# Value projection of the shared K/V layer rewritten as a seven-product block scheme, with weight sums staged through DRAM and the key and query-input schedule reordered around it

A Trainium2 kernel in Tile, reviewed for correctness before it was run.

## The reference

~~~python
import math
import jax, jax.numpy as jnp
from jax import lax
import numpy as np
D_MODEL = 1024
BATCH = 1
SEQ = 512
DEPTH = 2
HEAD_DIM = 64
A_GROUPS = ((128, 1), (512, 4), (2048, 16))
A_HEADS_PER_GROUP = 4
A_HEADS = A_HEADS_PER_GROUP * len(A_GROUPS)
A_WIDTH = A_HEADS * HEAD_DIM
B_HEADS = D_MODEL // HEAD_DIM
B_WIDTH = B_HEADS * HEAD_DIM
N_A = DEPTH // 2
N_B = DEPTH - N_A
D_FF = 2816
CONV_W = 3
ROPE_DIM = HEAD_DIM // 4
ROPE_THETA = 500000.0
BLK = 128
EPS = 1e-6
NEG = -1e30
kernel_name = "yoco_dilated_fox_convffn_trunk"
def rms_norm(x, g):
    x32 = x.astype(jnp.float32)
    y = x32 * lax.rsqrt(jnp.mean(x32 * x32, axis=-1, keepdims=True) + EPS)
    return (y * g.astype(jnp.float32)).astype(x.dtype)
def rope_tables(T):
    pos = jnp.arange(T, dtype=jnp.float32)
    inv = ROPE_THETA ** (-jnp.arange(0, ROPE_DIM, 2, dtype=jnp.float32) / ROPE_DIM)
    ang = pos[:, None] * inv[None, :]
    return jnp.cos(ang), jnp.sin(ang)
def apply_rope(t, cos, sin):
    half = ROPE_DIM // 2
    c = cos[None, :, None, :].astype(t.dtype)
    s = sin[None, :, None, :].astype(t.dtype)
    x1 = t[..., :half]
    x2 = t[..., half:ROPE_DIM]
    return jnp.concatenate([x1 * c - x2 * s, x2 * c + x1 * s, t[..., ROPE_DIM:]], axis=-1)
def banded_attention(q, k, v, n_back):
    N, L, H, D = q.shape
    nb = L // BLK
    qb = q.reshape(N, nb, BLK, H, D)
    kb = k.reshape(N, nb, BLK, H, D)
    vb = v.reshape(N, nb, BLK, H, D)
    def with_prev(t):
        prev = jnp.pad(t[:, :-1], ((0, 0), (1, 0), (0, 0), (0, 0), (0, 0)))
        return jnp.concatenate([prev, t], axis=2)
    kc, vc = with_prev(kb), with_prev(vb)
    s = jnp.einsum('nbqhd,nbkhd->nbhqk', qb, kc).astype(jnp.float32) * (D ** -0.5)
    rel = (jnp.arange(BLK)[:, None] + BLK) - jnp.arange(2 * BLK)[None, :]
    band = (rel >= 0) & (rel <= n_back)
    has_prev = (jnp.arange(nb)[:, None, None] > 0) | (jnp.arange(2 * BLK)[None, None, :] >= BLK)
    mask = band[None] & has_prev
    s = jnp.where(mask[None, :, None], s, NEG)
    m = jnp.max(s, axis=-1, keepdims=True)
    p = jnp.exp(s - m)
    l = jnp.sum(p, axis=-1, keepdims=True)
    o = jnp.einsum('nbhqk,nbkhd->nbqhd', (p / l).astype(v.dtype), vc)
    lse = (m + jnp.log(l))[..., 0]
    return o.reshape(N, L, H, D), lse.transpose(0, 1, 3, 2).reshape(N, L, H)
def dilated_mixer(xn, w_qkv, w_o, cos, sin):
    B, T, _ = xn.shape
    qkv = xn @ w_qkv
    q, k, v = jnp.split(qkv, 3, axis=-1)
    q = apply_rope(q.reshape(B, T, A_HEADS, HEAD_DIM), cos, sin)
    k = apply_rope(k.reshape(B, T, A_HEADS, HEAD_DIM), cos, sin)
    v = v.reshape(B, T, A_HEADS, HEAD_DIM)
    G = A_HEADS_PER_GROUP
    outs, lses = [], []
    for g, (window, r) in enumerate(A_GROUPS):
        L = T // r
        Lp = -(-L // BLK) * BLK
        def gather(t):
            t = t[:, :, g * G:(g + 1) * G].reshape(B, L, r, G, HEAD_DIM)
            t = t.transpose(0, 2, 1, 3, 4).reshape(B * r, L, G, HEAD_DIM)
            return jnp.pad(t, ((0, 0), (0, Lp - L), (0, 0), (0, 0)))
        o, lse = banded_attention(gather(q), gather(k), gather(v), window // r)
        o = o[:, :L].reshape(B, r, L, G, HEAD_DIM).transpose(0, 2, 1, 3, 4).reshape(B, T, G, HEAD_DIM)
        lse = lse[:, :L].reshape(B, r, L, G).transpose(0, 2, 1, 3).reshape(B, T, G)
        outs.append(o)
        lses.append(lse)
    alpha = jax.nn.softmax(jnp.stack(lses, axis=0), axis=0)
    o = jnp.concatenate([outs[g] * alpha[g][..., None].astype(outs[g].dtype)
                         for g in range(len(A_GROUPS))], axis=2)
    return o.reshape(B, T, A_WIDTH) @ w_o
def fox_mixer(xn, w_q, w_o, k, v, c):
    B, T, _ = xn.shape
    q = (xn @ w_q).reshape(B, T, B_HEADS, HEAD_DIM)
    c_t = c.transpose(0, 2, 1)
    scale = HEAD_DIM ** -0.5
    outs = []
    for i in range(T // BLK):
        q0, q1 = i * BLK, (i + 1) * BLK
        s = jnp.einsum('bqhd,bkhd->bhqk', q[:, q0:q1], k[:, :q1]).astype(jnp.float32) * scale
        s = s + (c_t[:, :, q0:q1, None] - c_t[:, :, None, :q1])
        causal = jnp.arange(q0, q1)[:, None] >= jnp.arange(q1)[None, :]
        s = jnp.where(causal, s, NEG)
        p = jax.nn.softmax(s, axis=-1).astype(v.dtype)
        outs.append(jnp.einsum('bhqk,bkhd->bqhd', p, v[:, :q1]))
    o = jnp.concatenate(outs, axis=1)
    return o.reshape(B, T, B_WIDTH) @ w_o
def conv_ffn(xn, w_up, cw, cb, w_down):
    a = xn @ w_up
    T = a.shape[1]
    ap = jnp.pad(a, ((0, 0), (CONV_W - 1, 0), (0, 0)))
    a = sum(ap[:, j:j + T] * cw[j] for j in range(CONV_W)) + cb
    gate, val = jnp.split(a, 2, axis=-1)
    return (jax.nn.gelu(gate, approximate=True) * val) @ w_down
def setup_inputs(seed: int = 0) -> dict:
    key = jax.random.key(seed)
    ks = jax.random.split(key, 14)
    def nrm(k, shape, fan_in):
        return jax.random.normal(k, shape, jnp.float32) * fan_in ** -0.5
    return {
        "x": jax.random.normal(ks[0], (BATCH, SEQ, D_MODEL), jnp.float32),
        "norm_gains": 1.0 + 0.05 * jax.random.normal(ks[1], (DEPTH, 4, D_MODEL), jnp.float32),
        "w_qkv_a": nrm(ks[2], (N_A, D_MODEL, 3 * A_WIDTH), D_MODEL),
        "w_o_a": nrm(ks[3], (N_A, A_WIDTH, D_MODEL), A_WIDTH),
        "w_q_b": nrm(ks[4], (N_B, D_MODEL, B_WIDTH), D_MODEL),
        "w_o_b": nrm(ks[5], (N_B, B_WIDTH, D_MODEL), B_WIDTH),
        "kv_norm": 1.0 + 0.05 * jax.random.normal(ks[6], (D_MODEL,), jnp.float32),
        "w_kvf": nrm(ks[7], (D_MODEL, 2 * B_WIDTH + B_HEADS), D_MODEL),
        "b_f": 3.0 + 0.5 * jax.random.normal(ks[8], (B_HEADS,), jnp.float32),
        "w_up": nrm(ks[9], (DEPTH, D_MODEL, 2 * D_FF), D_MODEL),
        "conv_w": nrm(ks[10], (DEPTH, CONV_W, 2 * D_FF), CONV_W),
        "conv_b": 0.01 * jax.random.normal(ks[11], (DEPTH, 2 * D_FF), jnp.float32),
        "w_down": nrm(ks[12], (DEPTH, D_FF, D_MODEL), D_FF),
    }
def reference(x, norm_gains, w_qkv_a, w_o_a, w_q_b, w_o_b, kv_norm, w_kvf, b_f,
              w_up, conv_w, conv_b, w_down):
    B, T, _ = x.shape
    cos, sin = rope_tables(T)
    h = x
    k_sh = v_sh = c_sh = None
    for l in range(DEPTH):
        g = norm_gains[l]
        if l < N_A:
            mix = dilated_mixer(rms_norm(h, g[0]), w_qkv_a[l], w_o_a[l], cos, sin)
        else:
            if l == N_A:
                kvf = rms_norm(h, kv_norm) @ w_kvf
                k_sh = kvf[..., :B_WIDTH].reshape(B, T, B_HEADS, HEAD_DIM)
                v_sh = kvf[..., B_WIDTH:2 * B_WIDTH].reshape(B, T, B_HEADS, HEAD_DIM)
                log_f = jax.nn.log_sigmoid((kvf[..., 2 * B_WIDTH:] + b_f).astype(jnp.float32))
                c_sh = jnp.cumsum(log_f, axis=1)
            j = l - N_A
            mix = fox_mixer(rms_norm(h, g[0]), w_q_b[j], w_o_b[j], k_sh, v_sh, c_sh)
        h = h + rms_norm(mix, g[1])
        f = conv_ffn(rms_norm(h, g[2]), w_up[l], conv_w[l], conv_b[l], w_down[l])
        h = h + rms_norm(f, g[3])
    return h
_drawn_inputs = setup_inputs
def setup_inputs(seed=0):
    import zlib
    import numpy as np
    out = dict(_drawn_inputs(seed))
    spreads = {}
    factors = {'conv_b': 4.734}
    for name, (base, spread) in spreads.items():
        noise = np.random.default_rng([zlib.crc32(name.encode()), seed]).standard_normal(out[name].shape)
        drawn = base * np.exp(spread * noise) if base else spread * noise
        out[name] = __import__('jax').numpy.asarray(drawn.astype(out[name].dtype))
    for name, factor in factors.items():
        out[name] = (out[name] * factor).astype(out[name].dtype)
    return out
~~~

## The kernel before

This version passed the check below.

Parts that the change does not touch are left out, as marked.

~~~python
from contextlib import ExitStack
from itertools import chain
import concourse.bass as bass
import concourse.tile as tile
from concourse import mybir
from concourse.masks import make_identity
from concourse._compat import with_exitstack
F32 = mybir.dt.float32
F32R = mybir.dt.float32r
BF16 = mybir.dt.bfloat16
AF = mybir.ActivationFunctionType
ALU = mybir.AluOpType
D = 1024
T = 512
NB = 4
KD = D // 128
HD = 64
DFF = 2816
NF = DFF // 128
EPS = 1e-6
NEG = -1e30
BIG = 3.0e38
PAIRS = range(2, 10)
ND = NF // 2
LAST = 3
class Weights:
    def __init__(self, nc, new_raw, new_pair, pieces):
        self.nc, self.new_raw, self.new_pair, self.pieces = nc, new_raw, new_pair, pieces
        self.ahead, self.ahead_dma = 4, 2
# ... lines 30 to 32 left out
    def load(self, n):
        while self.n_dma < min(n, len(self.pieces)):
# ... lines 35 to 38 left out
            self.n_dma += 1
    def high(self, minus=False, copy=None):
        if self.n_split < len(self.pieces):
            self.load(self.n_split + 1 + self.ahead_dma)
# ... lines 43 to 53 left out
    def minus(self):
        raw, pair = self.half_done[-1]
        self.nc.scalar.activation(pair[:, 1], raw, AF.Copy, scale=-1.0)
    def low(self):
        if self.half_done:
            raw, pair = self.half_done.pop()
# ... lines 60 to 68 left out
            self.n_split += 1
    def take(self, k):
        self.load(self.n_split + k + self.ahead_dma)
        raws = [self.raw.pop(self.n_split + i) for i in range(k)]
        self.n_split += k
        return raws
    def low_added(self):
        if self.half_done:
# ... lines 77 to 79 left out
            self.n_split += 1
    def high_added(self):
        self.high(True)
        self.low_added()
    def split(self, n):
        while self.n_split < min(n, len(self.pieces)):
            self.high()
            self.low()
    def get(self):
        self.n_get += 1
        self.split(self.n_get + self.ahead - 1)
        return self.ready.pop(self.n_get - 1)
@with_exitstack
def trunk_kernel(ctx, tc, x, norm_gains, w_qkv_a, w_o_a, w_q_b, w_o_b, kv_norm, w_kvf, b_f,
                 w_up, conv_w, conv_b, w_down, rope, out):
    nc = tc.nc
    act, dve, pool, pe, sp = nc.scalar, nc.vector, nc.gpsimd, nc.tensor, nc.sync
    cst = ctx.enter_context(tc.tile_pool(name="cst", bufs=1))
    p8 = ctx.enter_context(tc.tile_pool(name="p8", bufs=16))
    p4 = ctx.enter_context(tc.tile_pool(name="p4", bufs=10))
    p2 = ctx.enter_context(tc.tile_pool(name="p2", bufs=8))
    sml = ctx.enter_context(tc.tile_pool(name="sml", bufs=6))
    psp = ctx.enter_context(tc.tile_pool(name="psp", bufs=8, space=bass.MemoryType.PSUM))
    def t8(shape, dt=F32, name="t8"):
        return p8.tile(shape, dt, tag="t8", name=name)
    def t4(shape, dt=F32, name="t4"):
        return p4.tile(shape, dt, tag="t4", name=name)
    def t2(shape, dt=F32, name="t2"):
        return p2.tile(shape, dt, tag="t2", name=name)
    def bank(shape, name="bank"):
        return psp.tile(shape, F32, tag="ps", name=name)
    def small(n, name):
        return sml.tile([128, n], F32, tag=name, name=name)
    xv, outv = x[0], out[0]
    def cols(w, k0, nk, c0, nc_):
        return w[k0 * 128:(k0 + nk) * 128, c0:c0 + nc_].rearrange("(k p) c -> p k c", p=128)
    wqkv = w_qkv_a[0]
    pieces = []
    def add(f):
        pieces.append(f)
    for g in range(3):
        for s in range(4):
# ... lines 122 to 126 left out
        if g == 0:
            for s in range(2):
                add(lambda raw, s=s: [(raw.rearrange("p (k c) -> p k c", k=4),
                                       cols(wqkv, 4 * s, 4, 1536, 256))])
    for s in range(4):
        add(lambda raw, s=s: [(raw.rearrange("p (k c) -> p k c", k=2), cols(wqkv, 2 * s, 2, 1792, 512))])
    def add_rows(w, chunks):
        for kc in chunks:
            add(lambda raw, kc=kc: [(raw, w[kc * 128:(kc + 1) * 128, :])])
    def add_cols(w, c):
        add(lambda raw, c=c: [(raw.rearrange("p (k c) -> p k c", k=8), cols(w, 0, 8, c, 128))])
    dT = [tc.dram_tile([ND, 128, 2048], F32, name=f"dT{l}") for l in range(2)]
    def add_ffn(l):
        for c in range(NF):
            if c // 2 not in PAIRS:
                add_cols(w_up[l], c * 128)
                add_cols(w_up[l], DFF + c * 128)
            elif c % 2 == 0:
                for c0, k0 in ((0, 0), (DFF, 0), (DFF, 4), (0, 4)):
                    add(lambda raw, c=c0 + c * 128, k0=k0: [(raw.rearrange("p (k c) -> p k c", k=4),
                                                             cols(w_up[l], k0, 4, c, 256))])
        for j in range(ND):
            add(lambda raw, j=j: [(raw[:, 0:512], w_down[l][j * 256:j * 256 + 128, 0:512]),
                                  (raw[:, 512:1024], dT[l][j, :, 0:512])])
            add(lambda raw, j=j: [(raw, dT[l][j, :, 512:1536])])
        add_rows(w_down[l], range(1, NF, 2))
    add_rows(w_o_a[0], range(6))
    add_ffn(0)
    for hf in range(2):
        for s in range(4):
            add(lambda raw, hf=hf, s=s: [(raw.rearrange("p (k c) -> p k c", k=2),
                                          cols(w_kvf, 2 * s, 2, 1024 + hf * 512, 512))])
            if hf == 1 and s == 0:
                add_cols(w_q_b[0], 0)
        if hf == 0:
            for c in range(8):
                add_cols(w_kvf, c * 128)
    for c in range(1, 8):
        add_cols(w_q_b[0], c * 128)
    add_rows(w_o_b[0], range(8))
    add_ffn(1)
    early = []
    def new_raw(n):
        if n >= 6:
            return t4([128, 1024], name="wraw")
        if n % 2 == 0:
            early.append(t8([128, 2, 1024], name="wearly"))
        return early[-1][:, n % 2]
    W = Weights(nc, new_raw, lambda: t8([128, 2, 1024], F32R, name="w"), pieces)
    ctx.enter_context(tc.manual_schedule())
    h = cst.tile([128, NB, D], F32, name="h")
    def load_x(i, *blocks):
        s = slice(i * 512, (i + 1) * 512)
        for b in blocks:
            sp.dma_start(h[:, b, s], xv[b * 128:(b + 1) * 128, s])
    def load_gain(src, name):
        t = t4([128, D], name=name)
        sp.dma_start(t, bass.AP(tensor=src.tensor, offset=src.offset, ap=[[0, 128], [1, D]]))
        return t
    eps_t = cst.tile([128, 1], F32, name="eps_t")
    dve.memset(eps_t, EPS)
    load_x(0, 0)
    g_row = sml.tile([8, 128], F32, tag="grow", name="g_row", bufs=1)
    act.dma_start(g_row, norm_gains[0, 0].rearrange("(k p) -> k p", p=128))
    zero = t2([128, 512], BF16, name="zero")
    dve.memset(zero, 0.0)
    warm = bank([128, 512], name="warm")
    def warm_up(n):
        for i in range(n):
            pe.matmul(warm, zero[:, 0:128], zero, start=True, stop=True)
    W.load(1)
    load_x(0, 1)
    rt4 = t4([128, 4, 256], name="rope")
    rp = rt4[:, 0].rearrange("p (b c) -> p b c", c=32)
    act.activation(sml.tile([128, 1], F32, tag="sd", name="warm"), eps_t, AF.Sqrt)
    ident = cst.tile([128, 128], F32, name="ident")
# ... lines 203 to 206 left out
    gcol0 = sml.tile([128, 8], F32, tag="gcol0", name="gcol0", bufs=1)
# ... lines 208 to 216 left out
    mask0 = cst.tile([128, 256], F32, name="mask0")
    mask2 = cst.tile([128, 128], F32, name="mask2")
    pool.memset(mask0, 0.0)
    pool.affine_select(mask0[:, 0:128], mask0[:, 0:128], pattern=[[1, 128]], compare_op=ALU.is_ge,
                       fill=NEG, base=0, channel_multiplier=-1)
    pool.affine_select(mask0[:, 128:256], mask0[:, 128:256], pattern=[[-1, 128]], compare_op=ALU.is_ge,
                       fill=NEG, base=0, channel_multiplier=1)
    same = cst.tile([128, 4], F32, name="same")
    pool.tensor_copy(h[:, 2, 0:1], h[:, 0, 0:1])
    load_x(0, 2, 3)
    pool.tensor_copy(early[0][:, 1, 0:1], h[:, 1, 0:1])
    W.load(2)
    load_x(1, 0, 1)
# ... lines 230 to 232 left out
    W.load(4)
    def mm3(o, ah, al, bh, bl, first, last, shared=False):
        pe.matmul(o, ah, bh, start=first, stop=False, skip_group_check=shared)
        pe.matmul(o, ah, bl, start=False, stop=False, skip_group_check=shared)
# ... lines 237 to 268 left out
    class Mix:
        def __init__(self, gain):
            self.gain, self.st = gain, {}
        def half(self, b, n, hf, o):
            self.part(b, n, o, H2[hf], n == 1)
        def part(self, b, n, o, s, last):
            if n == 0:
                self.st[b] = (small(2, "ss"), t4([128, D], name="mix"), small(1, "sd"), small(1, "vr"))
# ... lines 277 to 285 left out
            dve.tensor_tensor(m[:, s], o, self.gain[:, s], ALU.mult)
        def add(self, b, parts=(slice(0, D),), done=None):
            _, m, sd, _ = self.st.pop(b)
            r = small(1, "rs")
# ... lines 290 to 294 left out
    def new_xT(name):
        hi = [t8([128, 4, T], F32R, name=f"{name}h{i}") for i in range(2)]
        lo = [t8([128, 4, T], F32R, name=f"{name}l{i}") for i in range(2)]
        return hi, lo
    def transpose_in(b, xn, xT, between=None):
        pts = []
        for i in range(2):
# ... lines 302 to 306 left out
        for i, pt in enumerate(pts):
# ... lines 308 to 311 left out
            dve.tensor_tensor(lo[:, :, s], pt, hi[:, :, s].bitcast(F32), ALU.subtract)
    def xs(xT, kc, s):
        return xT[0][kc // 4][:, kc % 4, s], xT[1][kc // 4][:, kc % 4, s]
    def feat_mm(w, xT, o, s):
        wh, wl = (t.rearrange("p (k c) -> p k c", k=8) for t in w)
        for kc in range(KD):
            bh, bl = xs(xT, kc, s)
            mm3(o[:, s], wh[:, kc, :], wl[:, kc, :], bh, bl, kc == 0, kc == KD - 1)
    ALL, LO, HI = slice(0, 512), slice(0, 256), slice(256, 512)
    class Proj:
# ... lines 322 to 324 left out
        def weight(self, kc):
            while len(self.w) <= kc:
                self.w[len(self.w)] = W.get()
            return self.w[kc]
        def step(self, kc, b, hf):
            ah, al = self.get_act(kc)
            w = self.weight(kc)
# ... lines 332 to 335 left out
        def both(self, kc, b):
            if (kc, b) not in self.done:
                self.done.add((kc, b))
                for hf in range(2):
                    self.step(kc, b, hf)
        def finish(self, bd, ahead, hook=None):
            n = self.KC - self.R
            if hook is None:
# ... lines 344 to 347 left out
            else:
                self.weight(n - 1)
                for b in range(NB):
                    if b == 2:
                        hook()
                    for kc in range(n):
                        self.both(kc, b)
            for b in range(NB):
                for hf in range(2):
                    for i in range(self.R):
                        if b == 0 and hf == 0:
                            W.ahead = ahead + self.R - i
                        self.step(n + i, b, hf)
                    bd.half(b, hf, hf, self.banks[b, hf])
            W.ahead = 4
    class Boundary:
        order = (0, 1, 2, 3)
        narrow = False
        def __init__(self, gain_mix, gain_next, name):
            self.mix, self.gain_next, self.name = Mix(gain_mix), gain_next, name
            self.xn, self.r = {}, {}
            self.xT = None
        def half(self, i, n, hf, o):
            b = self.order[i]
            self.mix.half(b, n, hf, o)
            if n == 0:
                if i >= 2:
                    self.transpose(self.order[i - 2])
                if i >= 1:
                    self.norm(self.order[i - 1])
            elif i == 3:
                self.mix.add(b, H2)
            else:
                self.mix.add(b)
        def norm(self, b):
            self.r[b] = (rstd_halves if b == self.order[3] else rstd_h)(b)
            self.xn[b] = normed(b, self.r[b], by_half(self.gain_next))
        def transpose(self, b):
            if self.xT is None:
                self.xT = new_xT(self.name)
            transpose_in(b, self.xn.pop(b), self.xT)
    class SharedBoundary(Boundary):
        order = (2, 3, 0, 1)
        def __init__(self, gain_mix, gains, name):
            super().__init__(gain_mix, None, name)
            self.gains = gains
        def half(self, i, n, hf, o):
            b = self.order[i]
            self.mix.half(b, n, hf, o)
            if (i, n) == (3, 0):
                self.transpose(self.order[1], lambda: self.norm(self.order[2]))
            elif n == 0 and i >= 1:
                self.norm(self.order[i - 1])
            if n == 1:
                self.mix.add(b)
            if (i, n) == (2, 1):
                self.transpose(self.order[0])
        def norm(self, b):
            self.r[b] = rstd_h(b)
            self.xn[b] = xn = t4([128, D], name="xn")
            dve.tensor_scalar(xn, h[:, b, :], self.r[b], None, ALU.mult)
        def transpose(self, b, later=None):
            if self.xT is None:
                self.xT = new_xT(self.name)
                self.nT = [t8([128, 4, T], name=f"nT{i}") for i in range(2)]
            xn, s = self.xn.pop(b), slice(b * 128, b * 128 + 128)
            pts, xfs = [], []
            for i in range(2):
                pt = bank([128, 4, 128], name="xt_ps")
                for k in range(4):
                    pe.transpose(pt[:, k, :], xn[:, (4 * i + k) * 128:(4 * i + k + 1) * 128], ident)
                xf = t2([128, 4, 128], name="xf")
                dve.tensor_tensor(xf, pt, self.gains[:, 4 * i:4 * i + 4, None].to_broadcast([128, 4, 128]), ALU.mult)
                pts.append(pt)
                xfs.append(xf)
            for i, xf in enumerate(xfs):
                hi, lo = self.xT[0][i][:, :, s], self.xT[1][i][:, :, s]
                act.copy(hi, xf)
                dve.tensor_tensor(lo, xf, hi.bitcast(F32), ALU.subtract)
            if later is not None:
                later()
            for i, pt in enumerate(pts):
                act.copy(self.nT[i][:, :, s], pt)
        def second(self, xT, kc):
            n, g = self.nT[kc // 4][:, kc % 4, :], self.gains[:, 8 + kc:9 + kc]
            hi, lo = xs(xT, kc, ALL)
            act.activation(hi, n, AF.Identity, scale=g)
            dve.scalar_tensor_tensor(lo, n, g, hi.bitcast(F32), ALU.mult, ALU.subtract)
    class Final:
        order = (2, 3, 0, 1)
        narrow = True
        def __init__(self, gain_mix):
            self.mix = Mix(gain_mix)
        def out(self, b, parts=H2):
            self.mix.add(b, parts, lambda s: sp.dma_start(outv[b * 128:(b + 1) * 128, s], h[:, b, s]))
        def half(self, i, n, hf, o):
            self.mix.half(self.order[i], n, hf, o)
            if n and i < 2:
                self.out(self.order[i])
        def part(self, b, n, o, c0):
            self.mix.part(b, n, o, slice(c0, c0 + o.shape[-1]), n == 2)
            if n == 0:
                self.out(self.order[2])
            if n == 2:
                self.out(b, (slice(0, 256), slice(256, 640), slice(640, D)))
    def first_products(bd, n):
        bd.norm(3)
        outs = [bank([128, T], name="first") for _ in range(n)]
        ws = []
        for i, o in enumerate(outs):
            if i == 1:
                W.ahead -= 1
            ws.append(W.get())
            feat_mm(ws[i], bd.xT, o, LO)
            if i < 2:
                bd.transpose(2 + i)
            if i == 1:
                W.ahead = 2
        for w, o in zip(ws, outs):
            feat_mm(w, bd.xT, o, HI)
        return outs
    def load_conv(l):
        rows = t2([44, 4, 128], name="cv_rows")
        for j in range(3):
            sp.dma_start(rows[:, j, :], conv_w[l, j].rearrange("(c p) -> c p", p=128))
        sp.dma_start(rows[:, 3, :], conv_b[l].rearrange("(c p) -> c p", p=128))
        return rows
    def conv_columns(rows):
# ... lines 476 to 478 left out
        cp = sml.tile([128, 4, 44], F32, tag="conv", name="conv", bufs=1)
        dve.tensor_copy(cp, pc)
        return cp
    def down_sums(pairs, place, queue, lag, behind, steps=False):
        live, n = [], len(pairs)
        def store(i):
            l, j = pairs[i]
            for q, t in enumerate(live[i]):
                queue.dma_start(dT[l][j, :, q * 1024:q * 1024 + 1024], t)
        for i in range(n + lag + behind):
            if i < n:
                l, j = pairs[i]
                a, b = place()
                live.append((a, b))
                r = w_down[l][j * 256:j * 256 + 256, :].rearrange("(c p) d -> c p d", p=128)
                sp.dma_start(a, r[0])
                sp.dma_start(b[:, 0:512], r[1, :, 512:1024])
                sp.dma_start(b[:, 512:1024], r[1, :, 0:512])
            single = steps and i - lag == n - 1
# ... lines 498 to 509 left out
    def in_one():
        t = t8([128, 2, 1024], name="dsums")
        return t[:, 0], t[:, 1]
    def in_two():
        return [t4([128, 1024], name="dsums") for _ in range(2)]
    def ffn(l, bd, cp, nxt, ahead):
# ... lines 516 to 518 left out
        def biased(c, banks):
# ... lines 520 to 523 left out
            return bb
        def shifted(c, banks, bb, s):
            ps, ch = banks[s], s * NF + c
            for n in (1, 2):
# ... lines 528 to 539 left out
        def product():
            if gated:
# ... lines 542 to 545 left out
                pool.tensor_tensor(hc[c], bb[:, 0, :], bb[:, 1, :], ALU.mult)
        def glu(c, bb):
            act.activation(bb[:, 0, :], bb[:, 0, :], AF.Gelu_apprx_tanh)
            gated.append((c, bb))
# ... lines 550 to 553 left out
        XA, XB = [], []
# ... lines 555 to 580 left out
        def prepare(p):
            first = p == PAIRS[0]
            def high(a, raw):
                w[a] = t8([128, 2, 1024], F32R, name="w")
                act.copy(w[a][:, 0], raw)
                W2[p, a] = w[a].rearrange("p s (k c) -> p s k c", k=4)
            def low(a, raw, engine=dve):
                engine.tensor_tensor(w[a][:, 1], raw, w[a][:, 0].bitcast(F32), ALU.subtract)
            def added(a, raw):
# ... lines 590 to 642 left out
        H = slice(0, 512), slice(512, 1024)
# ... lines 644 to 687 left out
        db = {}
        def product_of(o, a, q, w, c, bp, first=False):
            s = slice(q * 256 + bp * 128, q * 256 + bp * 128 + 128)
            mm3(o, a[0][:, s], a[1][:, s], w[0][:, c], w[1][:, c], first, False, True)
# ... lines 692 to 698 left out
        def combine_one(bp):
# ... lines 700 to 706 left out
            dve.tensor_tensor(d, d, u3, ALU.add)
        def p_11(j, bp, part=slice(0, 512)):
            product_of(db[bp, 0][:, part], two[j][0], 1, two[j][1], part, bp)
        def p_21(j, bp):
# ... lines 711 to 716 left out
        def run(steps):
            for _ in steps:
                pass
        def down(nxt, ahead):
            pair_highs(3)
            for bp in range(2):
# ... lines 723 to 828 left out
        factors = dict(A11=x11, S2=(*XB, HI), S3=(*XA, HI), A12=x21, S1=(*XA, LO), A22=(*XB, LO), S4=x22)
        def times(p, a, outs, start=False):
            w = W2.pop((p, a))
            x = factors[a]
# ... lines 833 to 852 left out
        for p in PAIRS:
# ... lines 854 to 857 left out
            s17, s12 = (t2([128, 2, 256], name="csum") for _ in range(2))
            def sums(dst, os, src):
                for q in range(2):
                    dve.tensor_tensor(dst[q] if isinstance(dst, list) else dst[:, q], os[q], src[:, q], ALU.add)
# ... lines 862 to 935 left out
    st0 = sml.tile([128, 4, 8], F32, tag="st0", name="st0", bufs=1)
    st = sml.tile([128, 3, 4, 8], F32, tag="st", name="st", bufs=1)
    xT = new_xT("xa")
    xP = new_xT("xp")
    rt = sml.tile([128, 2, 4], F32, tag="rt", name="rt", bufs=1)
# ... lines 941 to 953 left out
    def by_fourth(a, spec="p k (l r) -> p k r l"):
        return a.rearrange(spec, r=4)
    def reorder(copy, *blocks, parts=(0, 1)):
        for i in parts:
            for b in blocks:
# ... lines 959 to 987 left out
    P = {}
# ... lines 989 to 994 left out
    def exps():
        while later_exps:
            later_exps.pop(0)()
    def scores(g, *blocks):
        q, todo = qkT[g], []
        n = 256 if g == 0 else 128
# ... lines 1001 to 1049 left out
    def factors():
        m, l = st[:, :, :, 0:4], st[:, :, :, 4:8]
        mn = sml.tile([128, 4, 4], F32, tag="f_mn", name="f_mn", bufs=1)
        f = sml.tile([128, 3, 4, 4], F32, tag="f_f", name="f_f", bufs=1)
        w = sml.tile([128, 3, 4, 4], F32, tag="f_w", name="f_w", bufs=1)
# ... lines 1055 to 1092 left out
    OT = {}
# ... lines 1094 to 1129 left out
    L = later
    W.ahead = 1
    ws, qk_banks = {}, {}
    def transposed0(b, i, k0=0, n=4):
# ... lines 1134 to 1136 left out
        return pt
    def high0(b, i, pt, k0=0):
        act.copy(xT[0][i][:, k0:k0 + pt.shape[1], b * 128:b * 128 + 128], pt)
    def low0(b, i, pt, k0=0):
        ks, s = slice(k0, k0 + pt.shape[1]), slice(b * 128, b * 128 + 128)
        dve.tensor_tensor(xT[1][i][:, ks, s], pt, xT[0][i][:, ks, s].bitcast(F32), ALU.subtract)
    def split0(i, *blocks):
        pts = [transposed0(b, i) for b in blocks]
        for b, pt in zip(blocks, pts):
# ... lines 1146 to 1233 left out
    next(sums)
    def wide_proj(g, name, post, between, sums=range(4)):
        banks = [bank([128, T], name=name) for _ in range(4)]
        for s in range(4):
# ... lines 1238 to 1250 left out
    def v_post(g, b, o):
# ... lines 1252 to 1255 left out
        act.activation(V[2][:, b, :], o[:, 256:512], AF.Identity, scale=factor(2, b))
    down0 = down_sums([*[(0, j) for j in range(ND)], (1, 8)], in_one, sp, 1, 1, True)
    v_proj0([[L(qk_transpose, 0, 0), L(qk_transpose, 0, 1), L(next, down0)],
             [L(qk_transpose, 0, 2), L(qk_transpose, 0, 3), L(scores, 0, 0, 1), L(next, sums), L(next, down0)]])
    wide_proj(1, "qk_ps", qk_post, [
        [],
        [L(scores, 0, 2, 3), L(next, sums)],
        [L(next, sums)],
        [stat_out, L(next, sums)]])
    wide_proj(2, "qk_ps", qk_post, [
        [L(next, sums)],
        [L(f, g, b) for f, g in ((p_transpose, 0), (qk_transpose, 1)) for b in range(4)],
        [L(scores, 1, 0, 1, 2, 3)],
        [exps, stat_in]])
    W.ahead = 3
    wide_proj(1, "v_ps", v_post, [
        [L(qk_transpose, 2, 0), L(qk_transpose, 2, 1)],
        [L(qk_transpose, 2, 2), L(qk_transpose, 2, 3), L(scores, 2, 0, 1)],
# ... lines 1274 to 1293 left out
    rows = load_conv(0)
    grow = t2([16, 128], name="g_rows")
    sp.dma_start(grow[0:8, :], kv_norm.rearrange("(k p) -> k p", p=128))
    sp.dma_start(grow[8:16, :], norm_gains[1, 0].rearrange("(k p) -> k p", p=128))
    gcol = sml.tile([128, 16], F32, tag="gcol", name="gcol", bufs=1)
    cp = []
    def late():
        cp.append(conv_columns(rows))
        pg = bank([128, 16], name="g_ps")
        pe.transpose(pg, grow, ident[:16, :16])
        dve.tensor_copy(gcol, pg)
    bd = Boundary(load_gain(norm_gains[0, 1], "gain01"), load_gain(norm_gains[0, 2], "gain02"), "xb")
    Proj(6, 4, lambda kc: (OT[kc // 2][:, 0, kc % 2, :], OT[kc // 2][:, 1, kc % 2, :])).finish(bd, 4, late)
    wf = t2([128, 8, 16], name="wf")
    sp.dma_start(wf, w_kvf[:, 2048:2064].rearrange("(k p) c -> p k c", p=128))
    wfp = sml.tile([128, 8, 48], F32R, tag="wfp", name="wfp", bufs=1)
    dve.memset(wfp[:, :, 16:32].bitcast(F32), 0.0)
    dve.tensor_copy(wfp[:, :, 0:16], wf)
    dve.tensor_tensor(wfp[:, :, 32:48], wf, wfp[:, :, 0:16].bitcast(F32), ALU.subtract)
    bfc = sml.tile([16, 1], F32, tag="bfc", name="bfc", bufs=1)
    sp.dma_start(bfc, b_f.rearrange("(p o) -> p o", o=1))
    bd2 = SharedBoundary(load_gain(norm_gains[0, 3], "gain03"), gcol, "xk")
    ffn(0, bd, cp[0], bd2, 4)
    kst = {}
    def keys(c):
        o = bank([128, T], name="k_ps")
        feat_mm(W.get(), bd2.xT, o, ALL)
        if c % 2 == 0:
            kst[c // 2] = t8([128, 2, 2, T], F32R, name=f"kst{c // 2}")
        k = kst[c // 2][:, c % 2]
        act.copy(k[:, 0], o)
        dve.tensor_tensor(k[:, 1], o, k[:, 0].bitcast(F32), ALU.subtract)
    c8 = t2([16, T], name="c8")
    def gates():
        fo = bank([48, T], name="f_ps")
        for kc in range(KD):
            for part in range(2):
                pe.matmul(fo, wfp[:, kc, :], xs(bd2.xT, kc, ALL)[part], start=kc + part == 0,
                          stop=kc + part == KD)
        z = t2([16, T], name="z")
        act.activation(z, fo[0:16], AF.Identity, bias=bfc)
        dve.tensor_tensor(z, fo[32:48], z, ALU.add)
        yield
        u = t2([16, T], name="u")
        e = t2([16, T], name="e")
        dve.tensor_scalar(u, z, -1.0, None, ALU.mult)
        dve.tensor_tensor(u, u, z, ALU.min)
        act.activation(e, u, AF.Exp)
        yield
        dve.tensor_scalar(u, e, 1.0, None, ALU.add)
        dve.scalar_tensor_tensor(e, u, -1.0, e, ALU.add, ALU.subtract)
        dve.tensor_scalar(z, z, 0.0, None, ALU.min)
        lg = t2([16, T], name="lg")
        act.activation(lg, u, AF.Ln)
        dve.reciprocal(u, u)
        yield
        dve.tensor_tensor(e, e, u, ALU.mult)
        dve.tensor_tensor(lg, lg, e, ALU.subtract)
        dve.tensor_tensor(z, z, lg, ALU.subtract)
        dve.memset(u, 1.0)
        yield
        dve.tensor_tensor_scan(c8, u, z, 0.0, ALU.mult, ALU.add)
        dve.tensor_scalar(c8, c8, 8.0, None, ALU.mult)
        yield
    Vt = {}
    def values(banks, w, s, blocks):
        for b in blocks:
            for k in range(2):
                kc = 2 * s + k
                ah, al = xs(bd2.xT, kc, slice(b * 128, b * 128 + 128))
                mm3(banks[b], ah, al, w[0][:, k, :], w[1][:, k, :], kc == 0, kc == KD - 1)
    def value_weight():
        return [t.rearrange("p (k c) -> p k c", k=2) for t in W.get()]
    def keep_values(hf, b, o):
        if hf not in Vt:
            Vt[hf] = t8([128, 4, 512], name=f"Vt{hf}")
        (act.copy if b % 2 else dve.tensor_copy)(Vt[hf][:, b, :], o)
    down1 = down_sums([(1, j) for j in range(6)], in_two, pool, 1, 0)
    first, second = bd2.order[:2], bd2.order[2:]
    gate = gates()
    banks = {b: bank([128, 512], name="v_ps") for b in bd2.order}
    wv = []
    W.ahead = 1
    for sp_, b in [(sp_, b) for b in bd2.order for sp_ in (0, 2)]:
        if len(wv) < 4:
            wv += [value_weight(), value_weight()]
        for s in (sp_, sp_ + 1):
            values(banks, wv[s], s, (b,))
        if (sp_, b) == (0, first[1]):
            bd2.transpose(second[0], lambda: bd2.norm(second[1]))
        if (sp_, b) == (0, second[0]):
            bd2.transpose(second[1])
            W.ahead = 3
        if b in second:
            W.split(min(W.n_split + 1, W.n_get + W.ahead))
            if sp_ == 2:
                for bb in (first[second.index(b)], b):
                    keep_values(0, bb, banks[bb])
    del wv
    next(down1)
    bia = {}
    def load_bias(n):
        j, i = divmod(n, 4)
        if j < 8:
            bia[j, i] = t = t4([128, 2, T], name="bias")
            m = (i + 1) * 128
            s = cd[i, 2 * j:2 * j + 2, :m]
            sp.dma_start(t[:, :, :m], bass.AP(tensor=s.tensor, offset=s.offset, ap=[[0, 128], [T, 2], [1, m]]))
    qT = {}
    qps = {}
    def q_part(j, i):
        if j >= 8:
            return
        if i == 0:
            qps[j] = (bank([128, T], name="q_ps"), [t.rearrange("p (k c) -> p k c", k=8) for t in W.get()])
        o, (wh, wl) = qps[j]
        for kc in (2 * i, 2 * i + 1):
            bh, bl = xs(xTq, kc, ALL)
            mm3(o, wh[:, kc, :], wl[:, kc, :], bh, bl, kc == 0, kc == KD - 1)
    def q_high(j):
        if j >= 8:
            return
        qT[j] = t8([128, 2, T], F32R, name="qst")
        act.copy(qT[j][:, 0], qps[j][0])
    def q_low(j):
        if j >= 8:
            return
        o, t = qps.pop(j)[0], qT[j]
        dve.tensor_tensor(t[:, 1], o, t[:, 0].bitcast(F32), ALU.subtract)
    cd = tc.dram_tile([4, 16, T], F32, name="cd")
    xTq = [], []
    for c in range(8):
        keys(c)
        for kc in range(2 * c, min(2 * c + 2, KD)):
            if kc % 4 == 0:
                for part, name in zip(xTq, ("xqh", "xql")):
                    part.append(t8([128, 4, T], F32R, name=f"{name}{kc // 4}"))
            bd2.second(xTq, kc)
        if 1 <= c <= 5:
            next(gate)
        if c in (0, 1):
            next(down1)
        if c == 6:
            for i in range(4):
                rel = t2([16, T], name="rel")
                dve.tensor_scalar(rel, c8, -1.0, c8[:, i * 128:i * 128 + 1], ALU.mult, ALU.add)
                sp.dma_start(cd[i], rel)
    banks = [bank([128, 512], name="v_ps") for _ in range(4)]
    for s in range(4):
        values(banks, value_weight(), s, range(4))
        next(down1, None)
        if s == 0:
            W.ahead = 2
            q_part(0, 0)
            q_part(0, 1)
            load_bias(0)
        elif s == 1:
            q_part(0, 2)
            load_bias(1)
        elif s == 2:
            q_part(0, 3)
            q_high(0)
            q_low(0)
            load_bias(2)
    for b in range(4):
        keep_values(1, b, banks[b])
    prob = {}
    def f_mask(j, i):
        d = bia[j, i][:, :, i * 128:(i + 1) * 128]
        pool.affine_select(d, d, pattern=[[0, 2], [-1, 128]], compare_op=ALU.is_ge, fill=NEG, base=0,
                           channel_multiplier=1)
    sc = {}
    def f_scores(j, blocks):
        wide = blocks[0] >= 2
        if not wide:
            both = [bank([128, 2, 256], name="s_ps") for _ in range(2)]
        k = kst[j // 2][:, j % 2]
        for i in blocks:
            nn = max(256, (i + 1) * 128)
            sc[j, i] = [bank([128, T], name="s_ps") for _ in range(2)] if wide else [o[:, i] for o in both]
            for qp, kp in ((0, 0), (0, 1), (1, 0)):
                for hh in range(2):
                    own = slice(64 * hh, 64 * hh + 64)
                    pe.matmul(sc[j, i][hh][:, :nn], qT[j][own, qp, i * 128:(i + 1) * 128], k[own, kp, :nn],
                              start=qp + kp == 0, stop=qp == 1)
    def f_exp(j, i):
        n = (i + 1) * 128
        s = sc.pop((j, i))
        bias = bia.pop((j, i))
        p = t4([128, 2, T], name="prob")
        nm, ls = small(2, "nm"), small(2, "ls")
        for hh in range(2):
            dve.tensor_tensor_reduce(p[:, hh, :n], s[hh][:, :n], bias[:, hh, :n], -0.125, BIG, ALU.add, ALU.min,
                                     nm[:, hh:hh + 1])
            act.activation(p[:, hh, :n], p[:, hh, :n], AF.Exp, bias=nm[:, hh:hh + 1], scale=-1.0,
# ... lines 1489 to 1498 left out
    def f_transpose(j, i):
        p, _ = prob.pop((j, i))
        for hh in range(2):
            if i >= 2 or hh == 0:
                o = bank([128, 4, 128], name="pT_ps")
                t = t2([128, 4, 128], name="pT")
            k0 = (i + 1) * hh if i < 2 else 0
            for k in range(i + 1):
                pe.transpose(o[:, k0 + k, :], p[:, hh, k * 128:(k + 1) * 128], ident)
            if i >= 2 or hh == 1:
                act.copy(t[:, :k0 + i + 1], o[:, :k0 + i + 1])
            pT[j, i, hh] = t[:, k0:k0 + i + 1]
    ops = {}
    OTb = {}
    def f_pv(j, i):
# ... lines 1514 to 1516 left out
        for k in range(i + 1):
            for hh in range(2):
                hd = 2 * j + hh
                pe.matmul(o[64 * hh:64 * hh + 64, i * 128:(i + 1) * 128],
                          Vt[hd // 8][:, k, (hd % 8) * 64:(hd % 8) * 64 + 64], pT[j, i, hh][:, k, :],
                          start=k == 0, stop=k == i)
        del pT[j, i, 0], pT[j, i, 1]
# ... lines 1524 to 1542 left out
    N = len(units)
# ... lines 1544 to 1612 left out
_INS = ["x", "norm_gains", "w_qkv_a", "w_o_a", "w_q_b", "w_o_b", "kv_norm", "w_kvf", "b_f",
        "w_up", "conv_w", "conv_b", "w_down"]
_OUTS = [((1, 512, 1024), "float32")]
# ... lines 1616 to 1624 left out
def kernel(**inputs):
# ... lines 1626 to 1633 left out
    for name, a in vals:
        arrays[f"in_{name}_dram"] = a
        args.append(nc.dram_tensor(f"in_{name}_dram", a.shape, _mybir.dt.from_np(a.dtype), kind="ExternalInput").ap())
    for i, (shape, dtype) in enumerate(_OUTS):
        dt = _mybir.dt.from_np(_np.dtype(dtype))
        args.append(nc.dram_tensor(f"out_{i}_dram", shape, dt, kind="ExternalOutput").ap())
# ... lines 1640 to 1644 left out
~~~

## The change

The value projection used eight block products of 256 tokens by 512 input features by 512 columns. The change replaces them with a Winograd-style scheme of seven. Input sums are formed in place in `bd2.X`, and weight sums are formed on the Vector engine, parked in the DRAM tile `vT` and streamed back through the weight queue. Normalised activations for the query input move to the DRAM tile `nD`, so that SBUF slots are free for the split sums. Key projections run before the value products that use sums, which gives the sums time to be produced, and the query-input work fills the gaps between value products.

~~~diff
--- before.py
+++ after.py
@@ -151,17 +151,31 @@
             add(lambda raw, j=j: [(raw, dT[l][j, :, 512:1536])])
         add_rows(w_down[l], range(1, NF, 2))
     add_rows(w_o_a[0], range(6))
     add_ffn(0)
-    for hf in range(2):
-        for s in range(4):
-            add(lambda raw, hf=hf, s=s: [(raw.rearrange("p (k c) -> p k c", k=2),
-                                          cols(w_kvf, 2 * s, 2, 1024 + hf * 512, 512))])
-            if hf == 1 and s == 0:
-                add_cols(w_q_b[0], 0)
-        if hf == 0:
-            for c in range(8):
-                add_cols(w_kvf, c * 128)
+    V_BLOCKS = (1024, 0), (1536, 0), (1024, 4), (1536, 4)
+    def value_block(n, p):
+        c, k = V_BLOCKS[n]
+        return cols(w_kvf, k + 2 * p, 2, c, 512)
+    def two_rows(raw):
+        return raw.rearrange("p (k c) -> p k c", k=2)
+    vT = tc.dram_tile([4, 2, 128, 1024], F32, name="vT")
+    def add_values(n):
+        for p in range(2):
+            add(lambda raw, p=p: [(two_rows(raw), value_block(n, p))])
+    def add_value_sums(n):
+        for p in range(2):
+            add(lambda raw, p=p: [(raw, vT[n, p])])
+    add_values(0)
+    add_values(2)
+    for c in range(8):
+        add_cols(w_kvf, c * 128)
+    ADDED = set(range(len(pieces), len(pieces) + 6))
+    for n in (3, 0, 2):
+        add_value_sums(n)
+    add_cols(w_q_b[0], 0)
+    add_value_sums(1)
+    add_values(3)
     for c in range(1, 8):
         add_cols(w_q_b[0], c * 128)
     add_rows(w_o_b[0], range(8))
     add_ffn(1)
@@ -408,16 +422,18 @@
             dve.tensor_scalar(xn, h[:, b, :], self.r[b], None, ALU.mult)
         def transpose(self, b, later=None):
             if self.xT is None:
                 self.xT = new_xT(self.name)
-                self.nT = [t8([128, 4, T], name=f"nT{i}") for i in range(2)]
+                self.X = [t8([128, 4, T], name=f"xf{i}") for i in range(2)]
+                self.nD = tc.dram_tile([NB, 2, 128, T], F32, name="nD")
+                self.n = {}
             xn, s = self.xn.pop(b), slice(b * 128, b * 128 + 128)
             pts, xfs = [], []
             for i in range(2):
                 pt = bank([128, 4, 128], name="xt_ps")
                 for k in range(4):
                     pe.transpose(pt[:, k, :], xn[:, (4 * i + k) * 128:(4 * i + k + 1) * 128], ident)
-                xf = t2([128, 4, 128], name="xf")
+                xf = self.X[i][:, :, s]
                 dve.tensor_tensor(xf, pt, self.gains[:, 4 * i:4 * i + 4, None].to_broadcast([128, 4, 128]), ALU.mult)
                 pts.append(pt)
                 xfs.append(xf)
             for i, xf in enumerate(xfs):
@@ -426,11 +442,35 @@
                 dve.tensor_tensor(lo, xf, hi.bitcast(F32), ALU.subtract)
             if later is not None:
                 later()
             for i, pt in enumerate(pts):
-                act.copy(self.nT[i][:, :, s], pt)
+                n = t2([128, T], name="nt")
+                act.copy(n.rearrange("p (k c) -> p k c", k=4), pt)
+                pool.dma_start(self.nD[b, i], n)
+        def sums(self):
+            (x11, x12), (x21, x22) = [[self.X[i][:, :, s] for i in range(2)] for s in (HI, LO)]
+            self.S = [[t8([128, 4, T], F32R, name=f"{n}{i}") for n in ("xsh", "xsl")] for i in range(2)]
+            todo = []
+            for o, a, b, n, s in ((x11, x21, x11, 0, HI), (x21, x21, x22, 1, LO), (x22, x22, x11, 0, LO),
+                                  (x12, x12, x22, 1, HI)):
+                dve.tensor_tensor(o, a, b, ALU.subtract)
+                act.copy(self.S[n][0][:, :, s], o)
+                todo.append((n, s, o))
+                yield
+            for n, s, o in sorted(todo, key=lambda e: e[0]):
+                hi, lo = self.S[n]
+                dve.tensor_tensor(lo[:, :, s], o, hi[:, :, s].bitcast(F32), ALU.subtract)
+                yield
+        def load_second(self, kc):
+            if kc < KD:
+                self.n[kc] = n = t2([128, NB, 128], name="nt")
+                s = slice((kc % 4) * 128, (kc % 4) * 128 + 128)
+                sp.dma_start(n, self.nD[:, kc // 4, :, s].rearrange("b p t -> p b t"))
         def second(self, xT, kc):
-            n, g = self.nT[kc // 4][:, kc % 4, :], self.gains[:, 8 + kc:9 + kc]
+            if kc == 0:
+                self.load_second(0)
+            self.load_second(kc + 1)
+            n, g = self.n.pop(kc).rearrange("p b t -> p (b t)"), self.gains[:, 8 + kc:9 + kc]
             hi, lo = xs(xT, kc, ALL)
             act.activation(hi, n, AF.Identity, scale=g)
             dve.scalar_tensor_tensor(lo, n, g, hi.bitcast(F32), ALU.mult, ALU.subtract)
     class Final:
@@ -1314,16 +1354,18 @@
     sp.dma_start(bfc, b_f.rearrange("(p o) -> p o", o=1))
     bd2 = SharedBoundary(load_gain(norm_gains[0, 3], "gain03"), gcol, "xk")
     ffn(0, bd, cp[0], bd2, 4)
     kst = {}
-    def keys(c):
-        o = bank([128, T], name="k_ps")
-        feat_mm(W.get(), bd2.xT, o, ALL)
+    def keep_keys(c, o):
         if c % 2 == 0:
             kst[c // 2] = t8([128, 2, 2, T], F32R, name=f"kst{c // 2}")
         k = kst[c // 2][:, c % 2]
         act.copy(k[:, 0], o)
         dve.tensor_tensor(k[:, 1], o, k[:, 0].bitcast(F32), ALU.subtract)
+    def keys(c):
+        o = bank([128, T], name="k_ps")
+        feat_mm(take(2), bd2.xT, o, ALL)
+        keep_keys(c, o)
     c8 = t2([16, T], name="c8")
     def gates():
         fo = bank([48, T], name="f_ps")
         for kc in range(KD):
@@ -1354,44 +1396,67 @@
         yield
         dve.tensor_tensor_scan(c8, u, z, 0.0, ALU.mult, ALU.add)
         dve.tensor_scalar(c8, c8, 8.0, None, ALU.mult)
         yield
-    Vt = {}
-    def values(banks, w, s, blocks):
-        for b in blocks:
-            for k in range(2):
-                kc = 2 * s + k
-                ah, al = xs(bd2.xT, kc, slice(b * 128, b * 128 + 128))
-                mm3(banks[b], ah, al, w[0][:, k, :], w[1][:, k, :], kc == 0, kc == KD - 1)
-    def value_weight():
-        return [t.rearrange("p (k c) -> p k c", k=2) for t in W.get()]
-    def keep_values(hf, b, o):
-        if hf not in Vt:
-            Vt[hf] = t8([128, 4, 512], name=f"Vt{hf}")
-        (act.copy if b % 2 else dve.tensor_copy)(Vt[hf][:, b, :], o)
+    def ahead(n):
+        while W.n_split < W.n_get + n:
+            if W.n_split in ADDED:
+                W.high_added()
+            else:
+                W.high()
+                W.low()
+    def take(n):
+        w = W.get()
+        ahead(n)
+        return w
+    def value_sums():
+        for p in range(2):
+            (a, b), (c, d) = in_two(), in_two()
+            for n, t in enumerate((a, b, c, d)):
+                sp.dma_start(two_rows(t), value_block(n, p))
+            yield
+            dve.tensor_tensor(d, b, d, ALU.add)
+            dve.tensor_tensor(b, a, b, ALU.add)
+            yield
+            dve.tensor_tensor(a, a, d, ALU.add)
+            dve.tensor_tensor(c, c, a, ALU.add)
+            for n, t in ((3, d), (1, b), (0, a), (2, c)):
+                pool.dma_start(vT[n, p], t)
+            yield
+    def values(outs, x, tok, w, start=True):
+        for p in range(2):
+            wh, wl = [two_rows(t) for t in w[p]]
+            for i in range(2):
+                s = slice(tok + i * 128, tok + i * 128 + 128)
+                for k in range(2):
+                    kc = 2 * p + k
+                    mm3(outs[i], x[0][:, kc, s], x[1][:, kc, s], wh[:, k], wl[:, k], start and kc == 0, kc == 3, True)
+    def two_banks(name):
+        return [bank([128, 512], name=name) for _ in range(2)]
     down1 = down_sums([(1, j) for j in range(6)], in_two, pool, 1, 0)
+    vsums = value_sums()
     first, second = bd2.order[:2], bd2.order[2:]
     gate = gates()
-    banks = {b: bank([128, 512], name="v_ps") for b in bd2.order}
-    wv = []
     W.ahead = 1
-    for sp_, b in [(sp_, b) for b in bd2.order for sp_ in (0, 2)]:
-        if len(wv) < 4:
-            wv += [value_weight(), value_weight()]
-        for s in (sp_, sp_ + 1):
-            values(banks, wv[s], s, (b,))
-        if (sp_, b) == (0, first[1]):
-            bd2.transpose(second[0], lambda: bd2.norm(second[1]))
-        if (sp_, b) == (0, second[0]):
-            bd2.transpose(second[1])
-            W.ahead = 3
-        if b in second:
-            W.split(min(W.n_split + 1, W.n_get + W.ahead))
-            if sp_ == 2:
-                for bb in (first[second.index(b)], b):
-                    keep_values(0, bb, banks[bb])
-    del wv
-    next(down1)
+    wv = [[W.get() for _ in range(2)] for _ in range(2)]
+    parts = [(bd2.xT[0][i], bd2.xT[1][i]) for i in range(2)]
+    v1, v11 = two_banks("v_ps"), two_banks("v_ps")
+    s1 = t4([128, 2, 512], name="s1")
+    def one_block(o, i, part):
+        s = slice(256 + i * 128, 384 + i * 128)
+        for p in range(2):
+            wh, wl = [two_rows(t) for t in wv[part][p]]
+            for k in range(2):
+                kc = 2 * p + k
+                mm3(o, parts[part][0][:, kc, s], parts[part][1][:, kc, s], wh[:, k], wl[:, k], kc == 0, kc == 3)
+    one_block(v1[0], 0, 0)
+    act.copy(s1[:, 0], v1[0])
+    W.split(W.n_split + 1)
+    one_block(v11[0], 0, 1)
+    one_block(v1[1], 1, 0)
+    bd2.transpose(second[0], lambda: bd2.norm(second[1]))
+    act.copy(s1[:, 1], v1[1])
+    one_block(v11[1], 1, 1)
     bia = {}
     def load_bias(n):
         j, i = divmod(n, 4)
         if j < 8:
@@ -1421,43 +1486,77 @@
         o, t = qps.pop(j)[0], qT[j]
         dve.tensor_tensor(t[:, 1], o, t[:, 0].bitcast(F32), ALU.subtract)
     cd = tc.dram_tile([4, 16, T], F32, name="cd")
     xTq = [], []
-    for c in range(8):
+    def query_input(kc):
+        if kc % 4 == 0:
+            for part, name in zip(xTq, ("xqh", "xql")):
+                part.append(t8([128, 4, T], F32R, name=f"{name}{kc // 4}"))
+        bd2.second(xTq, kc)
+    kw, kb = [W.get() for _ in range(2)], two_banks("k_ps")
+    for c in range(2):
+        feat_mm(kw[c], bd2.xT, kb[c], HI)
+    bd2.transpose(second[1])
+    ahead(2)
+    for c in range(2):
+        feat_mm(kw[c], bd2.xT, kb[c], LO)
+        keep_keys(c, kb[c])
+    xsums = bd2.sums()
+    for c in range(2, 8):
+        next(xsums, None)
         keys(c)
-        for kc in range(2 * c, min(2 * c + 2, KD)):
-            if kc % 4 == 0:
-                for part, name in zip(xTq, ("xqh", "xql")):
-                    part.append(t8([128, 4, T], F32R, name=f"{name}{kc // 4}"))
-            bd2.second(xTq, kc)
-        if 1 <= c <= 5:
+        next(xsums, None)
+        if c <= 6:
             next(gate)
-        if c in (0, 1):
-            next(down1)
-        if c == 6:
+        next(vsums, None)
+        if c == 7:
             for i in range(4):
                 rel = t2([16, T], name="rel")
                 dve.tensor_scalar(rel, c8, -1.0, c8[:, i * 128:i * 128 + 1], ALU.mult, ALU.add)
                 sp.dma_start(cd[i], rel)
-    banks = [bank([128, 512], name="v_ps") for _ in range(4)]
-    for s in range(4):
-        values(banks, value_weight(), s, range(4))
-        next(down1, None)
-        if s == 0:
-            W.ahead = 2
-            q_part(0, 0)
-            q_part(0, 1)
-            load_bias(0)
-        elif s == 1:
-            q_part(0, 2)
-            load_bias(1)
-        elif s == 2:
-            q_part(0, 3)
-            q_high(0)
-            q_low(0)
-            load_bias(2)
-    for b in range(4):
-        keep_values(1, b, banks[b])
+    for _ in xsums:
+        pass
+    Vt = [t8([128, 4, 512], name=f"Vt{i}") for i in range(1)]
+    for i in range(2):
+        dve.tensor_tensor(Vt[0][:, 2 + i], v11[i], s1[:, i], ALU.add)
+    S = bd2.S
+    v3, v2, v4 = two_banks("v_ps"), two_banks("v_ps"), two_banks("v_ps")
+    values(v3, parts[1], 0, [take(2) for _ in range(2)])
+    next(down1)
+    values(v2, S[0], 0, [take(2) for _ in range(2)])
+    query_input(0)
+    r, r2 = [[t2([128, 512], name="vr") for _ in range(2)] for _ in range(2)]
+    for i in range(2):
+        dve.tensor_tensor(r[i], v2[i], s1[:, i], ALU.subtract)
+    query_input(1)
+    next(down1)
+    values(v4, S[0], 256, [take(2) for _ in range(2)])
+    for kc in (2, 3, 4):
+        query_input(kc)
+    for i in range(2):
+        dve.tensor_tensor(r[i], r[i], v4[i], ALU.add)
+        dve.tensor_tensor(Vt[0][:, i], v3[i], r[i], ALU.subtract)
+    Vt.append(t8([128, 4, 512], name="Vt1"))
+    q_part(0, 0)
+    load_bias(0)
+    values(v2, S[1], 0, [take(2) for _ in range(2)], False)
+    q_part(0, 1)
+    for i in range(2):
+        dve.tensor_tensor(r2[i], v2[i], s1[:, i], ALU.subtract)
+        dve.tensor_tensor(Vt[1][:, i], v4[i], r2[i], ALU.add)
+    for kc in (5, 6, 7):
+        query_input(kc)
+    load_bias(1)
+    q_part(0, 2)
+    load_bias(2)
+    q_part(0, 3)
+    q_high(0)
+    q_low(0)
+    values(v2, S[1], 256, [take(1) for _ in range(2)], False)
+    for i in range(2):
+        dve.tensor_tensor(Vt[1][:, 2 + i], v2[i], s1[:, i], ALU.subtract)
+    for _ in down1:
+        pass
     prob = {}
     def f_mask(j, i):
         d = bia[j, i][:, :, i * 128:(i + 1) * 128]
         pool.affine_select(d, d, pattern=[[0, 2], [-1, 128]], compare_op=ALU.is_ge, fill=NEG, base=0,
~~~

## The check

The check is the build for the chip, then a run in the instruction-level simulator with its race detector on. The run must end, and the outputs must be finite and agree with the reference within bounds. The ways it can end:

A. it passes
B. a data race: two accesses to the same memory (SBUF, PSUM or DRAM) that nothing orders, a PSUM bank conflict among them
C. a semaphore race: a wait that different increments can meet, or an increment or clear that is not ordered with a wait and can change what the wait sees
D. deadlock or hang: instructions wait on each other for ever, whether the build finds the cycle, the simulator stops, or the run times out
E. NaN or inf turns up in an output or on the way
F. wrong values: finite, but they differ from the reference by more than the check allows
G. a read of memory that was never written or still holds another tile's data, or an access out of bounds
H. the build refuses the kernel: no space, an operand or instruction that the hardware rules do not allow, or a check of the builder such as low-precision accumulation
I. the chip stops the program with an error

## The review, before the run

**Order of writes and reads of `vT` (least trusted).** `vT` is written only by `pool.dma_start(vT[n, p], t)` in `value_sums`. It is read only by the queue pieces from `add_value_sums`, whose DMAs are issued inside `W.load`. Under `manual_schedule`, program order decides which access counts as first.

`value_sums` has three yields per `p`, and the stores come before the third. The only advance is `next(vsums, None)`, once per trip for c = 2..7 and after `keys(c)`. So the p=0 stores are issued at the end of c=4, and the p=1 stores at the end of c=7.

Number the key pieces 0..7. Then `vT[3,0]` is piece 8 and `vT[3,1]` is piece 9. `keys(c)` calls `take(2)`, which splits until `n_split = n_get + 2 = c + 3`.
- At c=7, `n_split` must reach 10, so piece 9 is split inside `keys(7)` and loaded there at the latest. That is before the p=1 stores are issued. This holds even with no DMA lookahead.
- With the initial `ahead_dma = 2`, `high` calls `load(n_split + 1 + 2)`. At c=4 it splits piece 6 and so loads piece 8. The p=0 stores follow only later in that trip.

Both halves of `vT[3]` are therefore read before they are written. Dependency tracking cannot help, because it sees a read followed by a write and holds the store behind the read. The bytes are NaN or refused.

**Algebra.** Write A1x for tokens HI and A2x for LO. The input sums are G = A21−A11 (`S[0]` HI), E = A22−G (`S[0]` LO), D = A21−A22 (`S[1]` LO) and F = A12−E (`S[1]` HI). The weight sums are d = B12+B22, b = B11+B12, a = B11+d and c = B21+a.
- `Vt[1][:, 2 + i]` = Ea + Db + F·B22 − A11B11 = A11B12 + A12B22, which is correct.
- `Vt[1][:, i]` is `v4` added to `r2`, which requires v4 = G·d.
- `Vt[0][:, i]` requires v3 = A22·c.

The queue order is `for n in (3, 0, 2)`, with d stored at 3 and c at 2. So `v3` receives d and `v4` receives c. Both LO-token outputs would be finite but wrong even if the ordering were repaired. This is a second, later fault.

**Slots, `t8` (16).** The peak in the key loop is 15. At c=5, for example: xT 4, one remaining X, S 4, three weights, kst 3. While `vT[1]` is taken, S 2 + weights 5 + kst 4 + Vt 1 + xq 4 = 16, which fits exactly. The last `take(1)` also reaches 16. No slot cycle is found.

**Slots, `t4` (10).** `s1` 1, raw pieces 3 and `value_sums` 4 make 8. Later, bias 3 + `s1` 1 + `down1` 2 + raw 3 = 9. Both fit.

**Slots, `t2` (8).** The gate temporaries, `rel`, `nt` and `r`/`r2` overlap little enough to fit.

**PSUM.** `v11` (2 banks) lives through the key loop beside one key bank and the gate bank. Later v3, v2 and v4 hold 6, and v3 is freed before `q_ps`. `v2` is read between groups and continued with `start=False`. The Trainium skill's PSUM page allows a synchronised mid-group read, and no later start touches those banks. `kb` fills HI and then LO with a new start; HI is already complete, as in `first_products`.

**`nD`.** All four blocks are transposed and stored before `query_input(0)`. The `b p t -> p b t` layout matches the token order. Safe.

**In-place `sums`.** Each operand is overwritten only after its earlier use, and the low parts read final values. Safe.

**Gates.** Five yields fall in c=2..6, and `c8` is used at c=7. Safe.

The first visible failure should be the read of unwritten `vT`. It may be reported as a NaN instead.

A 2%, B 2%, C 1%, D 5%, E 21%, F 14%, G 51%, H 3%, I 1%

Forecast: G

## The result

The version produced NaN or inf.

~~~text
NonfiniteError: vT_77 has 131072 nan elements, 100%
~~~

## The repair

A later version passed the same check. Against the failing version:

~~~diff
--- before.py
+++ after.py
@@ -164,19 +164,19 @@
             add(lambda raw, p=p: [(two_rows(raw), value_block(n, p))])
     def add_value_sums(n):
         for p in range(2):
             add(lambda raw, p=p: [(raw, vT[n, p])])
     add_values(0)
     add_values(2)
     for c in range(8):
         add_cols(w_kvf, c * 128)
     ADDED = set(range(len(pieces), len(pieces) + 6))
-    for n in (3, 0, 2):
+    for n in (2, 0, 3):
         add_value_sums(n)
     add_cols(w_q_b[0], 0)
     add_value_sums(1)
     add_values(3)
     for c in range(1, 8):
         add_cols(w_q_b[0], c * 128)
     add_rows(w_o_b[0], range(8))
     add_ffn(1)
     early = []
@@ -1490,30 +1490,34 @@
     def query_input(kc):
         if kc % 4 == 0:
             for part, name in zip(xTq, ("xqh", "xql")):
                 part.append(t8([128, 4, T], F32R, name=f"{name}{kc // 4}"))
         bd2.second(xTq, kc)
     kw, kb = [W.get() for _ in range(2)], two_banks("k_ps")
     for c in range(2):
         feat_mm(kw[c], bd2.xT, kb[c], HI)
     bd2.transpose(second[1])
+    next(vsums)
     ahead(2)
     for c in range(2):
         feat_mm(kw[c], bd2.xT, kb[c], LO)
         keep_keys(c, kb[c])
+        next(vsums)
+    next(vsums)
     xsums = bd2.sums()
     for c in range(2, 8):
         next(xsums, None)
         keys(c)
         next(xsums, None)
         if c <= 6:
             next(gate)
-        next(vsums, None)
+        if c <= 3:
+            next(vsums)
         if c == 7:
             for i in range(4):
                 rel = t2([16, T], name="rel")
                 dve.tensor_scalar(rel, c8, -1.0, c8[:, i * 128:i * 128 + 1], ALU.mult, ALU.add)
                 sp.dma_start(cd[i], rel)
     for _ in xsums:
         pass
     Vt = [t8([128, 4, 512], name=f"Vt{i}") for i in range(1)]
     for i in range(2):
~~~

## Which parts matter

Each of these was run through the same check:

- the repair without its part at lines 1510 to 1510 (from `next(vsums, None)`) of the failing version: passed the check
- only the part of the repair at lines 1503 to 1503 (from `xsums = bd2.sums()`) of the failing version: gave wrong values ("output 0 (1, 512, 1024): relative error 4.555e-01 (under 2e-2 is asked for); farthest at (0, 56, 1010): 1.0580004453659058 for -6.662545680999756")
- the repair without its part at lines 173 to 173 (from `for n in (3, 0, 2):`) of the failing version: gave wrong values ("output 0 (1, 512, 1024): relative error 4.555e-01 (under 2e-2 is asked for); farthest at (0, 56, 1010): 1.0580004453659058 for -6.662545680999756")
- only the part of the repair at lines 173 to 173 (from `for n in (3, 0, 2):`) of the failing version: produced NaN or inf, as before
- only the part of the repair at lines 1499 to 1499 (from `ahead(2)`) of the failing version: produced NaN or inf, as before
- only the part of the repair at lines 1510 to 1510 (from `next(vsums, None)`) of the failing version: produced NaN or inf, as before

## Why

The NaN comes from loads of `vT` that the code issues before the stores that fill it. `vT` has one writer, `pool.dma_start(vT[n, p], t)` in `value_sums`. Its reader is the weight queue, through `add(lambda raw, p=p: [(raw, vT[n, p])])`.

**Stores.** `value_sums` yields three times for each `p`, and the four stores run in the third advance. The failing version advances it only by `next(vsums, None)` after `keys(c)`, for c = 2 to 7. The p=0 stores therefore come at the end of c=4, and the p=1 stores at the end of c=7.

**Loads.** Number the key weights 0 to 7. Piece 8 is then `vT[3, 0]` and piece 9 is `vT[3, 1]`. `keys(c)` calls `take(2)`, which brings `n_split` to c + 3. Each `high` first calls `self.load(self.n_split + 1 + self.ahead_dma)`. With the initial `ahead_dma` of 2:
- `keys(4)` splits piece 6 and loads up to piece 8, before the p=0 stores at the end of that trip;
- `keys(5)` loads piece 9, two trips before the p=1 stores.

Even without lookahead, `keys(7)` must split piece 9 before the p=1 stores. A load that comes first in the code gets no dependency on a later store. The message fits: 131072 is 128 × 1024, exactly one `vT[n, p]` slice, all of it NaN. It does not say which slice; the count above gives `vT[3, 0]`.

**A second fault lies behind it.** `for n in (3, 0, 2)` sets the order in which the products receive their weights. `value_sums` stores d = B12+B22 at 3 and c = B21+B11+B12+B22 at 2. `Vt[0][:, i]` needs `v3` = A22·c and `v4` = (A21−A11)·d. The failing order gives `v3` the sum d and `v4` the sum c, which spoils both column halves of tokens 0 to 255.

**The repair.**
- The part at 1503 adds a `next(vsums)` inside the c = 0, 1 loop, which runs twice, and one after it. Alone it puts the p=0 stores before c=2 and the p=1 stores at the end of c=4, ahead of `keys(5)`. Run alone, it removed the NaN and left a relative error of 4.555e-01.
- The part at 173 swaps the order to (2, 0, 3). Without it the repair gave the same 4.555e-01; alone it still gave NaN. The repair without 1503 was not run; by the count it would advance `value_sums` only three times and load `vT[2, 1]` with no p=1 stores issued, so both parts are needed.
- The part at 1499 adds one earlier advance. Alone it gave NaN: by the count, the p=1 stores then come at the end of c=6, still after `keys(5)`. With 1503 present and the loop not limited by 1510, it adds margin.
- The part at 1510 limits the loop to c ≤ 3. The repair passed without it, because `next(vsums, None)` on a finished generator does nothing.

These changes cure the faults: the stores really precede the loads, and each product gets its own weight sum. The smallest repair the evidence suggests is 1503 together with 173 (not run). Whether 1499 is needed is not settled by a run.

## On a chip

Yes. By the code, the early load would bring in whatever that DRAM held, since nothing orders it after the store, and the swapped sums would give wrong rows of the value projection for tokens 0 to 255, and so a wrong output, in any case. This rests on the code and its arithmetic; nothing shown was run on a chip.

## The review in hindsight

The review found the cause but chose G where the result was E. The step that decided it was setting the three yields per `p` against `n_split = c + 3`, which put the p=0 stores at the end of c=4, after piece 8 had been loaded in `keys(4)`. It also found the swapped order `(3, 0, 2)` and called it "a second, later fault". The runs bear that out: 1503 alone turned the NaN into wrong values.

The flaw is in the letter. The review wrote "The bytes are NaN or refused" and left the choice open. The case was narrower: no earlier use of `vT` appears in the code and its only writers are the `value_sums` stores, so the load meets DRAM never written, which is NaN in the simulator. The message named `vT_77` accordingly.

The review listed only `vT[3]` as read early. By the same count with `ahead_dma` of 2, `keys(7)` also loads piece 11, `vT[0, 1]`, before the p=1 stores. This does not alter the conclusion.

## What to carry to other kernels

When data goes out to DRAM and comes back through a prefetching queue, find the trip that issues the store and the trip that issues the load, lookahead included; a load that comes first in the code is not ordered behind the store. When a generator is advanced from a loop, count its yields up to the store. In a block scheme with precombined operands, write out which sum each product receives from the queue and expand the algebra: here a wrong queue order lay hidden behind the NaN and showed only once the NaN was gone.
